# A change to a kernel

A Trainium2 kernel in raw Bass. Each change is traced through the code before it is run; then its result is given, and at the end why.

## The inputs

From the reference program:

~~~python
D_MODEL = 1024
BATCH = 1
SEQ = 256
DEPTH = 2
CTX_LEN = 256
GRID_W = 64
N_MOD = 9
D_FF = 2816
NORM_EPS = 1e-6
ATT_HEADS = 8
ATT_KV_HEADS = 2
ATT_GROUP = ATT_HEADS // ATT_KV_HEADS
ATT_HD = 128
WINDOW = 128
ATT_BLOCK = 128
ROPE_THETA = 10000.0
ML_HEADS = 4
ML_HD = 256
ML_CHUNK = 64
GDN_HEADS = 8
GDN_HD = 128
GDN_CHUNK = 64
CONV_K = 5
N_BRANCH = 3
ATT_Q_W = ATT_HEADS * ATT_HD
ATT_KV_W = ATT_KV_HEADS * ATT_HD
ML_W = ML_HEADS * ML_HD
GDN_W = GDN_HEADS * GDN_HD
IN_SPLITS = (ATT_Q_W, ATT_KV_W, ATT_KV_W, ML_W, ML_W, ML_W, ML_W, 2 * ML_HEADS, 2 * ML_HEADS,
             GDN_W, GDN_W, GDN_W, GDN_W, 2 * GDN_HEADS, 2 * GDN_HEADS, N_BRANCH * D_MODEL)
N_IN = ATT_Q_W + 2 * ATT_KV_W + 4 * ML_W + 4 * ML_HEADS + 4 * GDN_W + 4 * GDN_HEADS + N_BRANCH * D_MODEL
CTX_OUTPUT_ONLY_PARTS = (0, 3, 6, 9, 12, 15)
kernel_name = 'hybrid_gated_parallel_mixer_dit_trunk'
~~~

The reference program's inputs, by name, type and shape:

~~~text
x: float32 [1, 256, 1024]
c: float32 [1, 1024]
ctx: float32 [1, 256, 1024]
c_ctx: float32 [1024]
w_ada: float32 [2, 1024, 9216]
b_ada: float32 [2, 9216]
norm_w: float32 [2, 3, 1024]
ffn_w_gate: float32 [2, 2, 1024, 2816]
ffn_w_up: float32 [2, 2, 1024, 2816]
ffn_w_down: float32 [2, 2, 2816, 1024]
w_in: float32 [2, 1024, 12848]
attn_qk_norm: float32 [2, 2, 128]
attn_sink: float32 [2, 8]
ml_i_bias: float32 [2, 2, 4]
ml_f_bias: float32 [2, 2, 4]
ml_norm_w: float32 [2, 4, 256]
gdn_conv_w: float32 [2, 3, 5, 1024]
gdn_a_log: float32 [2, 2, 8]
gdn_dt_bias: float32 [2, 2, 8]
gdn_norm_w: float32 [2, 128]
w_branch: float32 [2, 3, 1024, 1024]
w_out: float32 [2, 1024, 1024]
~~~

## The kernel

This version passes the check below. Parts that the changes do not touch are left out, as marked.

~~~python
from contextlib import contextmanager
import numpy as np
import concourse.bass as bass
from concourse import mybir
F32 = mybir.dt.float32
F32R = mybir.dt.float32r
BF16 = mybir.dt.bfloat16
ALU = mybir.AluOpType
ACT = mybir.ActivationFunctionType
AX = mybir.AxisListType
P = 128
DEPTH, D, DFF, NMOD = 2, 1024, 2816, 9
KT = D // P
FT = DFF // P
CTX, SEQ = 256, 256
T = CTX + SEQ
# ... lines 17 to 22 left out
GH = 8
CONV_K = 5
# ... lines 25 to 35 left out
LEVELS = (1, 2, 4, 8, 16, 32, 64)
# ... lines 37 to 43 left out
    def __init__(self, sem, per, times, credit=0):
        self.sem, self.per, self.times, self.credit = sem, per, times, credit
    def n(self, run, turn, j):
        return turn * self.per + (run * self.times * self.per + j + 1 + self.credit)
class Chain:
    def __init__(self, eng, sem):
        self.eng, self.sem, self.count, self.turn = eng, sem, 0, None
# ... lines 51 to 71 left out
def weight_jobs(w_gates, w_gate, w_up, w_down, w_in, w_branch, w_out):
    jobs = {}
    for step in STEPS:
# ... lines 75 to 81 left out
        elif kind == "gates":
            jobs[step] = [Job(1, [(w_gates[l], 0, KT, P * j, 0) for j in range(2)])]
        elif kind == "gdn":
            jobs[step] = [Job(GH, [(w_in[l], 0, KT, OFF[c], P) for c in (9, 10, 11, 12)])]
        elif kind == "mlstm":
            jobs[step] = [Job(MH, [(w_in[l], 0, KT, OFF[c] + P * t, MT * P) for c in (3, 4, 5, 6) for t in range(MT)])]
        elif kind == "attn":
# ... lines 89 to 91 left out
        elif kind == "merge":
# ... lines 93 to 96 left out
        elif kind == "out":
# ... lines 98 to 101 left out
def trunk_kernel(nc, tokens, smalls, consts, levels, w_ada, w_gates, w_gate, w_up, w_down, w_in, w_branch,
# ... lines 103 to 106 left out
    def place(name, shape, dt, where=None):
        size = int(np.prod(shape[1:])) * (2 if dt == BF16 else 4)
# ... lines 109 to 114 left out
    H = place("H", [P, KT * T], F32)
# ... lines 116 to 135 left out
    sq = place("sq", [P, KT, T], F32, a)
    rms = place("rms", [P, T], F32, a)
# ... lines 138 to 161 left out
    PAD = CONV_K // 2
# ... lines 163 to 171 left out
    conv_w = place("conv_w", [P, 3 * CONV_K], F32, a)
# ... lines 173 to 179 left out
    inv = place("inv", [P, 2, NB, P], F32, a)
    inv_t = place("inv_t", [P, 2, NB, P], F32, a)
    prod = place("prod", [P, 2, NB, P], F32, a)
# ... lines 183 to 214 left out
    bank = [nc.alloc_psum_tensor(f"bank{i}", [P, 512], F32) for i in range(8)]
    def event(name, per, times, credit=0):
        return Event(nc.alloc_semaphore(name), per, times, credit)
# ... lines 218 to 235 left out
    nmul_done = event("nmul_done", KT, 1)
    nmod_done = event("nmod_done", KT, 1)
    xn_ready = event("xn_ready", KT, 1)
# ... lines 239 to 242 left out
    gate_act = event("gate_act", 6, 1)
    gate_dve = event("gate_dve", 3, 1)
    gate_pe = event("gate_pe", 2, 1)
    pad_zeroed = event("pad_zeroed", 1, 1)
    conv_filled = event("conv_filled", 3, GH, credit=1)
    conv_done = event("conv_done", 3, GH, credit=3)
    conv_silu = event("conv_silu", 3, GH)
    g_filled = event("g_filled", 1, GH)
    g_gate_done = event("g_gate_done", 1, GH)
    qk_sq = event("qk_sq", 2, GH)
    qk_ss = event("qk_ss", 2, GH)
    qk_var = event("qk_var", 2, GH)
    qk_rms = event("qk_rms", 2, GH)
    qk_ready = event("qk_ready", 2, GH)
    tok_t = event("tok_t", 2, GH)
    tok_ready = event("tok_ready", 2, GH)
    kk_done = event("kk_done", 2, GH)
    pick_ready = event("pick_ready", 2, GH)
    gam_row = event("gam_row", 2, GH)
    exp_gam = event("exp_gam", 2, GH)
    arg_ready = event("arg_ready", 2, GH)
    decay_done = event("decay_done", 2, GH)
    l_ready = event("l_ready", 2, GH)
    l_turned = event("l_turned", 2, GH)
    a_ready = event("a_ready", 2, GH)
    inv0_ready = event("inv0_ready", 2, GH)
    inv0_turned = event("inv0_turned", 2, GH)
    inv0_copied = event("inv0_copied", 2, GH)
    NL = len(LEVELS) - 1
# ... lines 272 to 279 stand in the diff
    v_new_done = event("v_new_done", 2 * NB, GH)
    v_new_ready = event("v_new_ready", 2 * NB, GH)
    ds_done = event("ds_done", 2 * (NB - 1), GH)
    state_ready = event("state_ready", 2 * (NB - 1), GH)
    o_done = event("o_done", 2, GH)
    o_first = event("o_first", 1, GH)
    o_both = event("o_both", 1, GH)
    o_sq = event("o_sq", 1, GH)
    o_ss = event("o_ss", 1, GH)
    o_var = event("o_var", 1, GH)
    o_rms = event("o_rms", 1, GH)
    head_done = event("head_done", 1, GH, credit=1)
    m_filled = event("m_filled", 8, MH, credit=8)
    m_vt = event("m_vt", MT, MH)
    m_vt_ready = event("m_vt_ready", MT, MH, credit=MT)
    m_picked = event("m_picked", 2, MH)
    m_kq = event("m_kq", 3, MH)
    m_rows = event("m_rows", 2, MH)
    m_arg = event("m_arg", 2, MH)
    m_exp = event("m_exp", 2, MH)
    m_weighted = event("m_weighted", 2, MH)
    m_num = event("m_num", 2, MH)
    m_abs = event("m_abs", 2, MH)
    m_added = event("m_added", 2, MH, credit=2)
    m_sq = event("m_sq", 1, MH)
    m_ss = event("m_ss", 1, MH)
# ... lines 306 to 359 left out
    def joined(d, sb):
        out = []
        for t0, t1, _ in sorted(reach(d, sb)):
# ... lines 363 to 381 left out
    def _(sp):
# ... lines 383 to 385 left out
        sp.dma_start(H[:, :].rearrange("p (k t) -> p k t", k=KT),
# ... lines 387 to 394 left out
        def load(u, turn_units, i, unit):
            w, row, kn, col, step = unit
# ... lines 397 to 404 left out
        for step in STEPS:
            for n, job in enumerate(jobs[step]):
                u0, m = first_unit[step, n], len(job.units)
                start = 0
                if job.turns == 1 or u0 < 4:
                    for j, unit in enumerate(job.units):
                        load(u0 + j, m, 0, unit)
                    start = 1
                if start < job.turns:
                    with sp.Fori(start, job.turns) as i:
                        for j, unit in enumerate(job.units):
                            load(u0 + j, m, i, unit)
        sp.wait_ge(stream_ready.sem, stream_ready.n(len([s for s in STEPS if s[0] == "norm"]) - 1, 0, KT - 1))
        sp.dma_start(out.rearrange("(k p) t -> p k t", p=P),
                     H[:, :].rearrange("p (k t) -> p k t", k=KT)[:, :, CTX:T]).then_inc(out_done, 16)
        sp.wait_ge(out_done, 16)
    @blk.gpsimd
    def _(pool):
        def split(u, turn_units, i, kn):
# ... lines 424 to 432 left out
            nc.gpsimd.tensor_tensor(w_lo[:, u % 2, 0:n], raw[:, u % 4, 0:n], w_hi[:, u % 2, 0:n].bitcast(F32),
                                    ALU.subtract).then_inc(split_done, 1)
        def split_job(step, n, start=0):
            job, u0 = jobs[step][n], first_unit[step, n]
            m = len(job.units)
            if job.turns == 1 or u0 < 2:
                for j, unit in enumerate(job.units):
                    split(u0 + j, m, 0, unit[2])
                start = 1
            if start < job.turns:
                with pool.Fori(start, job.turns) as i:
                    for j, unit in enumerate(job.units):
                        split(u0 + j, m, i, unit[2])
# ... lines 446 to 459 left out
        for step in STEPS:
            kind, l, p = step
            if kind == "gdn":
# ... lines 463 to 465 left out
                with pool.Fori(0, GH - 1) as h:
# ... lines 467 to 470 left out
                    level_blocks(l, h, range(1, NL))
                level_blocks(l, GH - 1, range(NL))
# ... lines 473 to 476 left out
    def _(pe):
        mm = nc.tensor.matmul
        def unit(u, i, m, kn, dst, hi, lo, start=True, stop=True, rows=None):
            rows = range(kn) if rows is None else rows
            if rows[0] == 0:
                pe.wait_ge(split_done, m * i + (u + 1))
            for k in rows:
                wh, wl = w_hi[:, u % 2, P * k:P * k + P], w_lo[:, u % 2, P * k:P * k + P]
                mm(dst, wh, hi(k), start=start and k == 0, stop=False)
                mm(dst, wh, lo(k), start=False, stop=False)
                last = mm(dst, wl, hi(k), start=False, stop=stop and k == kn - 1)
            if rows[-1] == kn - 1:
                last.then_inc(unit_done, 1)
        def xh(k):
            return xn_hi[:, k, :]
        def xl(k):
            return xn_lo[:, k, :]
        def ada():
            pe.wait_ge(dma_small, 64)
            pe.wait_ge(cond_done.sem, 1)
            for l in range(DEPTH):
                for n in range(NMOD * 2):
                    g = l * NMOD * 2 + n
                    pe.wait_ge(dma_wide[g % NWIDE], 16 * (g // NWIDE + 1))
                    for k in range(KT):
                        last = mm(bank[l][0:ADA_M, :], cond_at[:, k, ADA_M - 2 - 2 * n:2 * ADA_M - 2 - 2 * n],
                                  wide[g % NWIDE][:, k, :], start=n == 0 and k == 0,
                                  stop=n == NMOD * 2 - 1 and k == KT - 1)
                    last.then_inc(ada_done.sem, 1)
            for l in range(DEPTH):
                pe.wait_ge(ada_copied.sem, ada_copied.n(0, 0, l))
                for t in range(4):
                    last = nc.tensor.transpose(bank[2 + l][:, ADA_M * t:ADA_M * t + ADA_M],
                                               ada_rows[0:ADA_M, l, P * t:P * t + P], ident[0:ADA_M, 0:ADA_M])
                last.then_inc(ada_turned.sem, 1)
        def norm(l, j):
            r = norm_run(l, j)
            for k in range(KT):
                pe.wait_ge(sq_done.sem, sq_done.n(r, 0, k))
                last = mm(bank[7][:, :], ones, sq[:, k, :], start=k == 0, stop=k == KT - 1)
            last.then_inc(ss_done.sem, 1)
# ... lines 518 to 529 stand in the diff
            with pe.Fori(0, 2) as i:
                for j in range(4):
                    pe.wait_ge(res_done.sem, res_done.n(r, i, j - 2))
                    for c, (k0, kn) in enumerate(DOWN_CUTS):
                        unit(u0 + 3 * j + c, i, 12, kn, bank[4 + j % 2][:, :],
                             lambda k: hid_hi[:, T * (k0 + k):T * (k0 + k) + T],
                             lambda k: hid_lo[:, T * (k0 + k):T * (k0 + k) + T],
                             start=c == 0, stop=c == 2)
        def gates(step, l):
# ... lines 539 to 546 stand in the diff
            last.then_inc(gate_pe.sem, 1)
            for b in range(NB):
                last = nc.tensor.transpose(bank[3][:, P * b:P * b + P], rows_m[:, P * b:P * b + P], ident)
            last.then_inc(gate_pe.sem, 1)
        def gdn_project(l, h, j, u, i, rows=range(KT)):
            if rows[0] == 0:
                if j == 0:
                    pe.wait_ge(conv_filled.sem, conv_filled.n(l, h, -1))
                elif j == 1:
                    pe.wait_ge(g_filled.sem, g_filled.n(l, h, -1))
                else:
                    pe.wait_ge(conv_filled.sem, conv_filled.n(l, h, j - 2))
            unit(u + j, i, 4, KT, bank[j % 2][:, :], xh, xl, rows=rows)
        def gdn_squares(l, h):
            for j in range(2):
                pe.wait_ge(qk_sq.sem, qk_sq.n(l, h, j))
                mm(bank[2 + j][:, :], ones, conv[:, j, :], start=True, stop=True).then_inc(qk_ss.sem, 1)
        def gdn_head(l, h, u0, more):
            q_t, k_t, v_t = qk_n[:, 0, :], qk_n[:, 1, :], qkv[:, 2, :]
            def blocks(b):
                return slice(P * b, P * b + P)
            def project(j, k0, k1):
                if more:
                    gdn_project(l, h + 1, j, u0 + 4, h, range(k0, k1))
            pe.wait_ge(qk_ready.sem, qk_ready.n(l, h, 0))
            for b in range(NB):
                last = nc.tensor.transpose(bank[3][:, blocks(b)], k_t[:, blocks(b)], ident)
            last.then_inc(tok_t.sem, 1)
            for d in range(2):
                pe.wait_ge(pick_ready.sem, pick_ready.n(l, h, d))
                mm(bank[4 + 2 * d][:, :], pick[:, d, :], rows_m[:, :], start=True,
# ... lines 578 to 580 left out
            for b in range(NB):
                last = nc.tensor.transpose(bank[2][:, blocks(b)], v_t[:, blocks(b)], ident)
            last.then_inc(tok_t.sem, 1)
            pe.wait_ge(qk_ready.sem, qk_ready.n(l, h, 1))
            for j, x in enumerate((k_t, q_t)):
                pe.wait_ge(tok_ready.sem, tok_ready.n(l, h, j))
                for b in range(NB):
                    last = mm(bank[3 - j][:, blocks(b)], k_t[:, blocks(b)], x[:, blocks(b)], start=True, stop=True)
                last.then_inc(kk_done.sem, 1)
                if j == 0:
                    project(0, 0, 4)
            for d in range(2):
                pe.wait_ge(l_ready.sem, l_ready.n(l, h, d))
                for b in range(NB):
                    last = nc.tensor.transpose(bank[5 + 2 * d][:, blocks(b)], prod[:, d, b, :], ident)
                last.then_inc(l_turned.sem, 1)
            project(0, 4, KT)
            project(1, 0, KT)
            for d in range(2):
                pe.wait_ge(inv0_ready.sem, inv0_ready.n(l, h, d))
                for b in range(NB):
                    last = nc.tensor.transpose(bank[4 + 2 * d][:, blocks(b)], inv[:, d, b, :], ident)
                last.then_inc(inv0_turned.sem, 1)
            for v in range(NL):
                for d in range(2):
                    j = 2 * v + d
                    pe.wait_ge(block_ready.sem, block_ready.n(l, h, j))
# ... lines 608 to 640 stand in the diff
                        mm(bank[4 + 2 * d][:, 0:P], k_t[:, blocks(b)], state[:, d, :], start=True,
                           stop=True).then_inc(ks_done.sem, 1)
                if i > 0:
                    project(3, i - 1, i)
                for d in range(2):
                    b = scan_order(d)[i]
                    if i > 0:
                        mm(bank[5 + 2 * d][:, blocks(b)], state[:, d, :], q_dec[:, d, b, :], start=True, stop=False)
                    pe.wait_ge(resid_ready.sem, resid_ready.n(l, h, 2 * i + d))
                    mm(bank[4 + 2 * d][:, P:2 * P], inv_t[:, d, b, :], resid[:, d, :], start=True,
                       stop=True).then_inc(v_new_done.sem, 1)
                if i == NB - 1:
                    project(3, 3, 5)
                for d in range(2):
                    b = scan_order(d)[i]
                    pe.wait_ge(v_new_ready.sem, v_new_ready.n(l, h, 2 * i + d))
                    if i < NB - 1:
                        mm(bank[4 + 2 * d][:, 2 * P:3 * P], k_end[:, d, b, :], v_new[:, d, :], start=True,
                           stop=True).then_inc(ds_done.sem, 1)
                    last = mm(bank[5 + 2 * d][:, blocks(b)], v_new[:, d, :], p_t[:, d, b, :], start=i == 0,
                              stop=True)
                    if i == NB - 1:
                        last.then_inc(o_done.sem, 1)
            project(3, 5, KT)
            pe.wait_ge(o_sq.sem, o_sq.n(l, h, 0))
            mm(bank[2][:, :], ones, prod[:, 0, :, :].rearrange("p b t -> p (b t)"), start=True,
# ... lines 667 to 673 stand in the diff
            with pe.Fori(0, GH - 1) as h:
                gdn_head(l, h, u0, True)
            gdn_head(l, GH - 1, u0, False)
        def mlstm_project(l, h, j, u0, m=8):
            pe.wait_ge(m_filled.sem, m_filled.n(l, h, j - 2))
            unit(u0 + j, h, m, KT, bank[j % 2][:, :], xh, xl)
        def mlstm_head(l, h, u0, more):
            def project(*js):
                for j in js if more else ():
                    pe.wait_ge(m_filled.sem, m_filled.n(l, h + 1, j - 2))
                    unit(u0 + 8 + j, h, 8, KT, bank[j % 2][:, :], xh, xl)
            pe.wait_ge(m_filled.sem, m_filled.n(l, h, 5))
            pe.wait_ge(m_head.sem, m_head.n(l, h, -1))
            for v in range(MT):
                for b in range(NB):
                    last = nc.tensor.transpose(bank[5 + v][:, P * b:P * b + P],
                                               m_qkv[:, 2, v, P * b:P * b + P], ident)
                last.then_inc(m_vt.sem, 1)
            for sb in range(NB):
                dst, c0, t0 = kq_view(sb)
                for v in range(MT):
                    last = mm(dst[:, c0:c0 + T - t0], m_qkv[:, 1, v, P * sb:P * sb + P], m_qkv[:, 0, v, t0:T],
                              start=v == 0, stop=v == MT - 1)
                if sb != 2:
                    last.then_inc(m_kq.sem, 1)
            project(0)
            for d in range(2):
# ... lines 701 to 705 left out
                mm(bank[5][:, :], m_pick[:, d, :], rows_m[:, :], start=True, stop=True)
                mm(bank[6][:, :], m_pick[0:64, d, :], rows_n[0:64, :], start=True, stop=True).then_inc(m_rows.sem, 1)
                project(*((1,) if d == 0 else (3, 4)))
                pe.wait_ge(m_weighted.sem, m_weighted.n(l, h, d))
                for n in range(1 + MT):
                    dst = bank[7] if n == 0 else bank[4 + n]
                    for i, sb in enumerate(by_reach(d)):
                        w = ones if n == 0 else m_vtok[:, sb, P * (n - 1):P * n]
                        for c0, c1 in joined(d, sb):
                            last = mm(dst[:, c0:c1], w, m_w[:, sb, c0:c1], start=i == 0, stop=i == NB - 1)
# ... lines 716 to 718 left out
            for v in range(MT):
                last = mm(bank[5][:, :], ones, m_tmp[:, v, :], start=v == 0, stop=v == MT - 1)
# ... lines 721 to 729 left out
        def attn_group(l, g, u0):
            def mean_square(j):
# ... lines 732 to 734 left out
                mm(bank[3][:, :], ones, t_sq[:, j % 2, :], start=True, stop=True).then_inc(t_ss.sem, 1)
            def rotary_partner(j):
# ... lines 737 to 739 left out
                mm(bank[4][:, 0:SEQ], rot, t_raw[:, 0 if j == 0 else j + 1, CTX:T], start=True,
                   stop=True).then_inc(t_turned.sem, 1)
            for j in range(NU):
                pe.wait_ge(t_filled.sem, t_filled.n(l, g, j - 2))
                unit(u0 + j, 0, 0, KT, bank[j % 2][:, :], xh, xl)
                if j == 1:
                    mean_square(0)
                elif j == 2:
# ... lines 748 to 752 left out
                elif j > 2:
# ... lines 754 to 761 left out
            def score(n):
                b, q = divmod(n, AG)
# ... lines 764 to 766 left out
                mm(bank[5 + n % 2][:, 0:keys], t_raw[:, 2 + q, P * b:P * b + P], t_raw[:, 0, 0:keys],
                   start=True, stop=True).then_inc(t_scored.sem, 1)
            def blend(b):
# ... lines 770 to 773 left out
                for k in range(kb):
                    last = mm(bank[7][:, :], t_vtok[:, k, :], t_pt[:, b % 2, k, :], start=k == 0, stop=k == kb - 1)
# ... lines 776 to 778 left out
            for n in range(n_first(l), NQ):
                b, q = divmod(n, AG)
# ... lines 781 to 796 left out
        def merge(step, l, p):
            u0, r = first_unit[step, 0], merge_run[step]
            pe.wait_ge(*branch_whole(l, p))
            with pe.Fori(0, KT // 2) as i:
                for j in range(2):
                    pe.wait_ge(b_done.sem, b_done.n(r, i, j - 2))
                    unit(u0 + 2 * j, i, 4, KT, bank[2 * j][:, :], xh, xl)
                    unit(u0 + 2 * j + 1, i, 4, KT, bank[2 * j + 1][:, :], yh, yl)
# ... lines 805 to 809 left out
        def project_out(step, l):
            u0 = first_unit[step, 0]
            pe.wait_ge(y_split.sem, y_split.n(l, 0, KT - 1))
            with pe.Fori(0, 2) as i:
                for j in range(4):
                    pe.wait_ge(out_res.sem, out_res.n(l, i, j - 2))
                    unit(u0 + j, i, 4, KT, bank[4 + j % 2][:, :], yh, yl)
        ada()
        for step in STEPS:
# ... lines 819 to 821 left out
            elif kind == "ffn":
                ffn(step, l, p)
            elif kind == "gates":
                gates(step, l)
            elif kind == "gdn":
                gdn(step, l)
            elif kind == "mlstm":
                mlstm(step, l)
            elif kind == "attn":
                attn(step, l)
            elif kind == "merge":
                merge(step, l, p)
            elif kind == "out":
                project_out(step, l)
    @blk.scalar
    def _(act):
# ... lines 838 to 845 left out
        def norm(l, j):
            r = norm_run(l, j)
            for k in range(KT):
                if r > 0:
                    act.wait_ge(stream_ready.sem, stream_ready.n(r - 1, 0, k))
                nc.scalar.activation(sq[:, k, :], H[:, T * k:T * k + T], ACT.Square).then_inc(sq_done.sem, 1)
            log_exp_tables()
            act.wait_ge(ss_done.sem, ss_done.n(r, 0, 0))
            inv_root(rms[:, :], bank[7][:, :], 1.0 / D, (r, 0), (rvar_done, 0), rms_done)
            for k in range(KT):
                act.wait_ge(nmul_done.sem, nmul_done.n(r, 0, k))
                for c, (a0, a1) in enumerate(HALVES):
                    last = nc.scalar.activation(sq[:, k, a0:a1], sq[:, k, a0:a1], ACT.Identity,
# ... lines 859 to 868 left out
        def gates(step, l):
# ... lines 870 to 873 left out
            A(gate_a[64:P, :], bank[0][64:P, :], ACT.Sigmoid).then_inc(gate_act.sem, 1)
            A(coef[:, :], sml[:, s0 + S_ALOG:s0 + S_ALOG + 1], ACT.Exp).then_inc(gate_act.sem, 1)
            act.wait_ge(gate_dve.sem, gate_dve.n(l, 0, 0))
            A(sofp[:, :], zed[:, :], ACT.Abs).then_inc(gate_act.sem, 1)
            act.wait_ge(gate_act.sem, gate_act.n(l, 0, 2))
            A(sofp[:, :], sofp[:, :], ACT.Exp, scale=-1.0).then_inc(gate_act.sem, 1)
            act.wait_ge(gate_act.sem, gate_act.n(l, 0, 3))
            A(sofp[:, :], sofp[:, :], ACT.Ln, bias=1.0).then_inc(gate_act.sem, 1)
            act.wait_ge(gate_dve.sem, gate_dve.n(l, 0, 2))
            A(col_b[:, :, :], col_g[:, :, 64:P], ACT.Exp).then_inc(gate_act.sem, 1)
# ... lines 884 to 902 left out
                inv_root(conv[:, j, :], bank[2 + j][:, :], 1.0, (l, h), (qk_var, j), qk_rms)
        def gdn_head(l, h, u0, more):
            A = nc.scalar.activation
            def by_block(x):
                return x.rearrange("p (b t) -> p b t", b=NB)
            def fill(j):
                if more:
                    gdn_fill(l, h + 1, j, h * 4 + (u0 + 4 + j + 1))
            act.wait_ge(tok_t.sem, tok_t.n(l, h, 0))
            A(k_tok[:, :, :], by_block(bank[3][:, :]), ACT.Copy).then_inc(tok_ready.sem, 1)
            for d in range(2):
                act.wait_ge(gam_row.sem, gam_row.n(l, h, d))
                A(inv_t[:, d, :, :], by_block(bank[4 + 2 * d][:, :]), ACT.Exp).then_inc(exp_gam.sem, 1)
            act.wait_ge(tok_t.sem, tok_t.n(l, h, 1))
            A(v_tok[:, :, :], by_block(bank[2][:, :]), ACT.Copy).then_inc(tok_ready.sem, 1)
            for d in range(2):
                act.wait_ge(arg_ready.sem, arg_ready.n(l, h, d))
                A(decay[:, d, :, :], decay[:, d, :, :], ACT.Exp).then_inc(decay_done.sem, 1)
            fill(0)
            fill(1)
            for d in range(2):
                act.wait_ge(inv0_turned.sem, inv0_turned.n(l, h, d))
                A(inv_t[:, d, :, :], by_block(bank[4 + 2 * d][:, :]), ACT.Copy).then_inc(inv0_copied.sem, 1)
            for v in range(NL):
                for d in range(2):
                    act.wait_ge(prod_done.sem, prod_done.n(l, h, 2 * v + d))
# ... lines 929 to 935 stand in the diff
                    if more:
                        gdn_silu(l, h + 1, 1)
                        gdn_square(l, h + 1, 1)
                    act.wait_ge(g_filled.sem, g_filled.n(l, h, 0))
                    act.wait_ge(head_done.sem, head_done.n(l, h, -1))
                    silu(g_gate[:, :], g_raw[:, :]).then_inc(g_gate_done.sem, 1)
                if v == 4:
                    if more:
                        gdn_silu(l, h + 1, 2)
                    log_exp_tables()
            if more:
                gdn_root(l, h + 1)
            for j in range(2 * NB):
                d = j % 2
                act.wait_ge(v_new_done.sem, v_new_done.n(l, h, j))
                A(v_new[:, d, :], bank[4 + 2 * d][:, P:2 * P], ACT.Copy).then_inc(v_new_ready.sem, 1)
            act.wait_ge(o_done.sem, o_done.n(l, h, 0))
            A(o_sum, bank[5][:, :], ACT.Copy).then_inc(o_first.sem, 1)
            act.wait_ge(o_both.sem, o_both.n(l, h, 0))
            A(prod[:, 0, :, :], by_block(o_sum), ACT.Square).then_inc(o_sq.sem, 1)
            fill(3)
            act.wait_ge(o_ss.sem, o_ss.n(l, h, 0))
            inv_root(prod[:, 1, :, :], by_block(bank[2][:, :]), 1.0 / P, (l, h), (o_var, 0), o_rms)
        def gdn(step, l):
            u0 = first_unit[step, 0]
            act.wait_ge(pad_zeroed.sem, pad_zeroed.n(l, 0, 0))
# ... lines 962 to 972 left out
        def mlstm_head(l, h, u0, more):
# ... lines 974 to 981 left out
            def refill(*js):
                for j in js if more else ():
# ... lines 984 to 1017 left out
            if more:
# ... lines 1019 to 1026 left out
        def attn_group(l, g, u0):
# ... lines 1028 to 1034 left out
            for j in range(NU):
# ... lines 1036 to 1045 left out
                elif j == 2:
# ... lines 1047 to 1049 left out
                elif j > 2:
                    root(j - 2)
            root(AG)
            def exps(n):
                b, q = divmod(n, AG)
# ... lines 1055 to 1061 left out
            for n in range(n_first(l), NQ):
                b, q = divmod(n, AG)
# ... lines 1064 to 1095 left out
        for step in STEPS:
# ... lines 1097 to 1099 left out
            elif kind == "ffn":
                ffn(step, l, p)
            elif kind == "gates":
                gates(step, l)
            elif kind == "gdn":
                gdn(step, l)
            elif kind == "mlstm":
                mlstm(step, l)
            elif kind == "attn":
                attn(step, l)
            elif kind == "merge":
                merge(step, l, p)
    @blk.vector
    def _(dve):
        step_of = Chain(dve, dve_step)
        V = nc.vector
        def modulation():
            V.memset(cond_at[:, :, :].rearrange("p k c -> p (k c)"), 0.0).then_inc(cond_zeroed.sem, 1)
            dve.wait_ge(dma_small, 64)
            step_of(V.tensor_copy(lev[:, :], lev_f[:, :]))
            for l in range(DEPTH):
                dve.wait_ge(ada_done.sem, ada_done.n(0, 0, (l + 1) * NMOD * 2 - 1))
                V.tensor_copy(ada_rows[0:ADA_M, l, :], bank[l][0:ADA_M, :]).then_inc(ada_copied.sem, 1)
            for l in range(DEPTH):
                dve.wait_ge(ada_turned.sem, ada_turned.n(0, 0, l))
                b = sml[:, l * S_LAYER + S_BADA:l * S_LAYER + S_BADA + NMOD * KT].rearrange(
                    "p (n t) -> p n t", t=4)
                for c in range(2):
                    turned = bank[2 + l][:, 0:4 * ADA_M].rearrange("p (t n c) -> p n t c", t=4, c=2)[:, :, :, c]
                    step_of(V.tensor_tensor(mod[:, l, :, :].rearrange("p (n t) c -> p n t c", t=4)[:, :, :, c],
                                            turned, b, ALU.add))
                for j in range(3):
                    w = sml[:, l * S_LAYER + S_NORM + KT * j:l * S_LAYER + S_NORM + KT * (j + 1)].unsqueeze(2)
                    step_of(V.scalar_tensor_tensor(
                        out=nscale[:, l, j, :, :], in0=mod[:, l, (3 * j + 1) * KT:(3 * j + 2) * KT, :], scalar=1.0,
                        in1=w.to_broadcast([P, KT, 2]), op0=ALU.add, op1=ALU.mult))
                    step_of(V.tensor_scalar(rgate[:, l, j, :, :], mod[:, l, (3 * j + 2) * KT:(3 * j + 3) * KT, :],
                                            1.0 if j == 1 else 0.5, None, ALU.mult))
            V.memset(eps_col[:, :], EPS).then_inc(mod_done.sem, 1)
            dve.wait_ge(mod_done.sem, 1)
# ... lines 1140 to 1148 stand in the diff
                                ALU.subtract).then_inc(xn_ready.sem, 1)
        def residual(n, i, l, j, src):
            at_n = (i * 4 + n) * T
            for c, (a0, a1) in enumerate(HALVES):
                h = H[:, bass.ds(at_n + a0, a1 - a0)] if not isinstance(i, int) else H[:, at_n + a0:at_n + a1]
                last = V.scalar_tensor_tensor(out=h, in0=src[:, a0:a1], scalar=rgate[:, l, j, i * 4 + n, c:c + 1],
                                              in1=h, op0=ALU.mult, op1=ALU.add)
            return last
        def ffn(step, l, p):
            r, u0 = 2 * l + p, first_unit[step, 0]
            with step_of.turns(0, FT // 2, 4) as i:
                for j in range(2):
                    dve.wait_ge(silu_done.sem, silu_done.n(r, i, j))
                    dve.wait_ge(unit_done, i * 4 + (u0 + 2 * j + 2))
                    step_of(V.tensor_tensor(hid[:, j, :], silu_g[:, j, :], bank[2 * j + 1][:, :], ALU.mult))
                    hi = hid_hi[:, bass.ds((i * 2 + j) * T, T)]
                    lo = hid_lo[:, bass.ds((i * 2 + j) * T, T)]
                    step_of(V.tensor_copy(hi, hid[:, j, :]))
                    V.tensor_tensor(lo, hid[:, j, :], hi.bitcast(F32), ALU.subtract).then_inc(hid_ready.sem, 1)
            u0 = first_unit[step, 1]
            dve.wait_ge(hid_ready.sem, hid_ready.n(r, FT // 2 - 1, 1))
            for i in range(2):
                for n in range(4):
                    dve.wait_ge(unit_done, i * 12 + (u0 + 3 * n + 3))
                    residual(n, i, l, 2 * p, bank[4 + n % 2]).then_inc(res_done.sem, 1)
            signal_stream(l, p)
# ... lines 1175 to 1178 left out
        def gates(step, l):
# ... lines 1180 to 1182 left out
            def scan(dst, src, rows, reverse, length, reset, op0, op1, data0):
                prev = None
                for n, t0 in enumerate(range(0, T, length)):
# ... lines 1186 to 1188 left out
                    views = [x[rows, cut][:, ::-1] if reverse else x[rows, cut] for x in (dst, data0, src)]
                    step_of(V.tensor_tensor_scan(views[0], views[1], views[2], prev, op0, op1))
                    e = t0 if reverse else t0 + length - 1
                    prev = dst[rows, e:e + 1]
            step_of(V.memset(unit_row[:, :], 1.0))
            dve.wait_ge(unit_done, u0 + 2)
            V.tensor_scalar(zed[:, :], bank[1][:, :], col(S_BB), col(S_SGN), ALU.add,
                            ALU.mult).then_inc(gate_dve.sem, 1)
            dve.wait_ge(gate_act.sem, gate_act.n(l, 0, 4))
# ... lines 1198 to 1203 left out
            step_of(V.tensor_tensor(gate_a[0:64, :], gate_a[0:64, :], cum[0:64, :], ALU.subtract))
# ... lines 1205 to 1208 left out
            V.scalar_tensor_tensor(out=rows_n[0:64, :], in0=cum[0:64, :], scalar=-1.0, in1=run_max[0:64, :],
                                   op0=ALU.mult, op1=ALU.subtract).then_inc(gate_dve.sem, 1)
# ... lines 1211 to 1215 left out
            c.then_inc(gate_dve.sem, 1)
            dve.wait_ge(gate_act.sem, gate_act.n(l, 0, 5))
            step_of(V.scalar_tensor_tensor(out=col_b[:, :, :], in0=col_b[:, :, :], scalar=-1.0,
                                           in1=col_a[:, :, 64:P], op0=ALU.mult, op1=ALU.mult))
        def gdn_conv_w(l, h):
            w0 = l * S_LAYER + S_CONV
            step_of(V.tensor_copy(conv_w[:, :], sml[:, bass.ds(h * (3 * CONV_K) + w0, 3 * CONV_K)]))
        def gdn_tap(l, h, n):
            j, k = divmod(n, CONV_K)
            acc = conv[:, j, :].rearrange("p (s t) -> p s t", s=2)
            tap, src = conv_w[:, n:n + 1], padded[:, j, :, k:k + CTX]
            if k == 0:
                dve.wait_ge(conv_filled.sem, conv_filled.n(l, h, j))
                if j == 2:
                    dve.wait_ge(conv_silu.sem, conv_silu.n(l, h, -1))
                step_of(V.tensor_scalar(acc, src, tap, None, ALU.mult))
            else:
                ins = V.scalar_tensor_tensor(out=acc, in0=src, scalar=tap, in1=acc, op0=ALU.mult, op1=ALU.add)
                if k < CONV_K - 1:
                    step_of(ins)
                else:
                    ins.then_inc(conv_done.sem, 1)
# ... lines 1238 to 1252 left out
        def gdn_head(l, h, more):
            s0 = l * S_LAYER
            q_t = qk_n[:, 0, :]
            def b4(x):
                return x.rearrange("p (b t) -> p b t", b=NB)
            def spread(x):
                return x.unsqueeze(2).to_broadcast([P, NB, P])
            for d in range(2):
                dve.wait_ge(exp_gam.sem, exp_gam.n(l, h, d))
                if d == 0:
                    dve.wait_ge(head_done.sem, head_done.n(l, h, -1))
                for b in range(NB):
                    last = V.scalar_tensor_tensor(
                        out=decay[:, d, b, :], in0=bank[4 + 2 * d][:, P * b:P * b + P],
                        scalar=lane_col[:, d, 0, b:b + 1], in1=con[:, C_MIN + P * d:C_MIN + P * d + P],
                        op0=ALU.subtract, op1=ALU.min)
                last.then_inc(arg_ready.sem, 1)
            for d in range(2):
                dve.wait_ge(kk_done.sem, kk_done.n(l, h, 0))
                dve.wait_ge(decay_done.sem, decay_done.n(l, h, d))
                V.tensor_tensor(prod[:, d, :, :], b4(bank[3][:, :]), decay[:, d, :, :], ALU.mult).then_inc(
                    l_ready.sem, 1)
            for d in range(2):
                e = chunk_end(d)
                dve.wait_ge(kk_done.sem, kk_done.n(l, h, 1))
                step_of(V.tensor_tensor(p_t[:, d, :, :], b4(bank[2][:, :]), decay[:, d, :, :], ALU.mult))
                step_of(V.tensor_copy(end_col[:, d, 0, :].unsqueeze(2), decay[:, d, :, e:e + 1]))
                step_of(V.tensor_copy(end_col[:, d, 1, :].unsqueeze(2), inv_t[:, d, :, e:e + 1]))
                step_of(V.tensor_tensor(q_dec[:, d, :, :], b4(q_t), inv_t[:, d, :, :], ALU.mult))
            for d in range(2):
                dve.wait_ge(l_turned.sem, l_turned.n(l, h, d))
                V.tensor_tensor(a_mat[:, d, :, :], b4(bank[5 + 2 * d][:, :]), spread(lane_col[:, d, 1, :]),
                                ALU.mult).then_inc(a_ready.sem, 1)
                dve.wait_ge(a_ready.sem, a_ready.n(l, h, d))
                m = lev[:, d * len(LEVELS) * P:(d * len(LEVELS) + 1) * P].unsqueeze(1).to_broadcast([P, NB, P])
# ... lines 1288 to 1312 stand in the diff
                    if i == 0:
                        dve.wait_ge(lane_ready.sem, lane_ready.n(l, h, d))
                        V.tensor_copy(resid[:, d, :], v_beta[:, d, b, :]).then_inc(resid_ready.sem, 1)
                    else:
                        dve.wait_ge(ks_done.sem, ks_done.n(l, h, 2 * (i - 1) + d))
                        V.scalar_tensor_tensor(
                            out=resid[:, d, :], in0=bank[4 + 2 * d][:, 0:P], scalar=lane_col[:, d, 2, b:b + 1],
                            in1=v_beta[:, d, b, :], op0=ALU.mult, op1=ALU.add).then_inc(resid_ready.sem, 1)
                if i < NB - 1:
                    for d in range(2):
                        b = scan_order(d)[i]
                        dve.wait_ge(ds_done.sem, ds_done.n(l, h, 2 * i + d))
                        if i == 0:
                            V.tensor_copy(state[:, d, :], bank[4 + 2 * d][:, 2 * P:3 * P]).then_inc(
                                state_ready.sem, 1)
                        else:
                            V.scalar_tensor_tensor(
                                out=state[:, d, :], in0=state[:, d, :], scalar=end_col[:, d, 1, b:b + 1],
                                in1=bank[4 + 2 * d][:, 2 * P:3 * P], op0=ALU.mult,
                                op1=ALU.add).then_inc(state_ready.sem, 1)
            dve.wait_ge(o_done.sem, o_done.n(l, h, 1))
            dve.wait_ge(o_first.sem, o_first.n(l, h, 0))
            V.tensor_tensor(o_sum, o_sum, bank[7][:, :], ALU.add).then_inc(o_both.sem, 1)
            if more:
                gdn_norm(l, h + 1)
            dve.wait_ge(o_rms.sem, o_rms.n(l, h, 0))
            step_of(V.tensor_tensor(b4(o_sum), b4(o_sum), prod[:, 1, :, :], ALU.mult))
# ... lines 1340 to 1345 left out
            V.tensor_tensor(lo, o_sum, hi.bitcast(F32), ALU.subtract).then_inc(head_done.sem, 1)
        def gdn(step, l):
            V.memset(padded[:, :, :, :].rearrange("p a b c -> p (a b c)"), 0.0).then_inc(pad_zeroed.sem, 1)
            dve.wait_ge(pad_zeroed.sem, pad_zeroed.n(l, 0, 0))
            gdn_conv_w(l, 0)
            for n in range(3 * CONV_K):
                gdn_tap(l, 0, n)
# ... lines 1353 to 1356 left out
        def mlstm_head(l, h, u0):
# ... lines 1358 to 1391 left out
            for v in range(MT):
# ... lines 1393 to 1397 left out
                last = V.tensor_tensor(lo, m_h[:, v, :], hi.bitcast(F32), ALU.subtract)
# ... lines 1399 to 1402 left out
        def attn_group(l, g, u0):
# ... lines 1404 to 1416 left out
            def split_o(b):
# ... lines 1418 to 1421 left out
                V.tensor_tensor(lo, t_o[:, :, :], hi.bitcast(F32), ALU.subtract).then_inc(t_osplit.sem, 1)
            def row_max(n):
                b, q = divmod(n, AG)
# ... lines 1425 to 1440 left out
            for n in range(n_first(l), NQ):
                b, q = divmod(n, AG)
# ... lines 1443 to 1470 left out
        def project_out(step, l):
            u0 = first_unit[step, 0]
            dve.wait_ge(b_done.sem, b_done.n(max(r for s, r in merge_run.items() if s[1] == l), KT // 2 - 1, 1))
            for k in range(KT):
                cut = slice(T * k, T * k + T)
                step_of(V.tensor_copy(y_hi[:, cut], y_sum[:, cut]))
                V.tensor_tensor(y_lo[:, cut], y_sum[:, cut], y_hi[:, cut].bitcast(F32),
                                ALU.subtract).then_inc(y_split.sem, 1)
# ... lines 1479 to 1486 left out
        for step in STEPS:
# ... lines 1488 to 1490 left out
            elif kind == "ffn":
                ffn(step, l, p)
            elif kind == "gates":
                gates(step, l)
            elif kind == "gdn":
                gdn(step, l)
            elif kind == "mlstm":
                mlstm(step, l)
            elif kind == "attn":
                attn(step, l)
            elif kind == "merge":
                merge(step, l, p)
            elif kind == "out":
                project_out(step, l)
    block.__exit__(None, None, None)
def _layout(**inputs):
# ... lines 1507 to 1512 left out
    for l in range(DEPTH):
# ... lines 1514 to 1516 left out
        s[:, S_CONV:S_CONV + 3 * GH * CONV_K] = a["gdn_conv_w"][l].reshape(3, CONV_K, GH, P).transpose(
# ... lines 1518 to 1554 left out
    inv = (f(10000.0) ** (-np.arange(quarter, dtype=f) / f(quarter))).astype(f)
    tok = np.arange(SEQ)
    for i in range(P):
        pos = (tok // 64 if i < half else tok % 64).astype(f)
        ang = pos * inv[i % quarter]
# ... lines 1560 to 1587 left out
~~~

## The check

Each version is built for the chip and then run in the instruction-level simulator with its race detector on. The run must end, and the outputs must be finite and agree with the reference within bounds. A version can fail by a data race, a semaphore race, a deadlock, NaN or inf, wrong values, a read of memory that it has not written, or a refusal by the build. The simulator fills memory that was never written with NaN and refuses most reads of bytes that still belong to an earlier tile. The race detector takes semaphore waits and drains, with what follows from them, as order. Queue order serves between TensorE's matmuls and transposes, except in the row-tile case below; on another engine it does not order a compute instruction's write after an earlier compute instruction's read, whatever the distance. It also counts as data races, when nothing orders them, two engines on one PSUM bank and 32-partition quadrant, reads included; two matmuls from different row tiles of one tiling mode into one bank and quadrant; and two Pool instructions in which different Q7 cores both read or both write the same 16 partitions, the cores being counted from each operand's start partition. A wait on an engine's compute instruction covers its earlier compute instructions. Most reads of SBUF or PSUM bytes last written under another tensor's name are refused, padding included.

## Change 1, to the kernel above

~~~diff
--- before.py
+++ after.py
@@ -272,8 +272,10 @@
     block_ready = event("block_ready", 2 * NL, GH)
     prod_done = event("prod_done", 2 * NL, GH)
     prod_ready = event("prod_ready", 2 * NL, GH)
-    corr_done = event("corr_done", 2 * NL, GH)
-    inv_ready = event("inv_ready", 2 * NL, GH)
+    corr_t_done = event("corr_t_done", 2 * NL, GH)
+    corr_done = event("corr_done", 2 * (NL - 1), GH)
+    inv_t_ready = event("inv_t_ready", 2 * NL, GH)
+    inv_ready = event("inv_ready", 2 * (NL - 1), GH)
     lane_ready = event("lane_ready", 2, GH)
     ks_done = event("ks_done", 2 * (NB - 1), GH)
     resid_ready = event("resid_ready", 2 * NB, GH)
@@ -518,12 +520,15 @@
         def ffn(step, l, p):
             r = 2 * l + p
             u0, nr = first_unit[step, 0], norm_run(l, 2 * p)
-            for k in range(KT):
-                pe.wait_ge(xn_ready.sem, xn_ready.n(nr, 0, k))
             with pe.Fori(0, FT // 2) as i:
                 for j in range(2):
                     pe.wait_ge(hid_ready.sem, hid_ready.n(r, i, j - 2))
-                    unit(u0 + 2 * j, i, 4, KT, bank[2 * j][:, :], xh, xl)
+                    if j == 0:
+                        for k in range(KT):
+                            pe.wait_ge(xn_ready.sem, xn_ready.n(nr, 0, k))
+                            unit(u0, i, 4, KT, bank[0][:, :], xh, xl, rows=(k,))
+                    else:
+                        unit(u0 + 2, i, 4, KT, bank[2][:, :], xh, xl)
                     unit(u0 + 2 * j + 1, i, 4, KT, bank[2 * j + 1][:, :], xh, xl)
             u0 = first_unit[step, 1]
             pe.wait_ge(hid_ready.sem, hid_ready.n(r, FT // 2 - 1, 1))
@@ -539,8 +544,12 @@
             u0 = first_unit[step, 0]
             for k in range(KT):
                 pe.wait_ge(xn_ready.sem, xn_ready.n(norm_run(l, 1), 0, k))
-            for j in range(2):
-                unit(u0 + j, 0, 2, KT, bank[j][:, :], xh, xl)
+                unit(u0, 0, 2, KT, bank[0][:, :], xh, xl, rows=(k,))
+            unit(u0 + 1, 0, 2, KT, bank[1][:, :], xh, xl)
+            pe.wait_ge(gate_act.sem, gate_act.n(l, 0, 0))
+            gdn_project(l, 0, 0, u0 + 2, 0)
+            pe.wait_ge(gate_dve.sem, gate_dve.n(l, 0, 0))
+            gdn_project(l, 0, 1, u0 + 2, 0)
             pe.wait_ge(gate_dve.sem, gate_dve.n(l, 0, 1))
             for b in range(NB):
                 last = nc.tensor.transpose(bank[2][:, P * b:P * b + P], gate_a[:, P * b:P * b + P], ident)
@@ -608,33 +617,36 @@
                     if v == 0:
                         pe.wait_ge(inv0_copied.sem, inv0_copied.n(l, h, d))
                     else:
-                        pe.wait_ge(inv_ready.sem, inv_ready.n(l, h, j - 2))
+                        pe.wait_ge(inv_t_ready.sem, inv_t_ready.n(l, h, j - 2))
                     for b in range(NB):
                         last = mm(bank[4 + 2 * d][:, blocks(b)], decay[:, d, b, :], inv_t[:, d, b, :],
                                   start=True, stop=True)
                     last.then_inc(prod_done.sem, 1)
                 if v == 0:
                     project(2, 0, 4)
-                elif v == 4 and more:
+                elif v == NL - 1 and more:
                     gdn_squares(l, h + 1)
                 for d in range(2):
                     j = 2 * v + d
                     pe.wait_ge(prod_ready.sem, prod_ready.n(l, h, j))
+                    if v > 0:
+                        pe.wait_ge(inv_ready.sem, inv_ready.n(l, h, j - 2))
                     for b in range(NB):
                         last = mm(bank[5 + 2 * d][:, blocks(b)], inv[:, d, b, :], prod[:, d, b, :],
                                   start=True, stop=True)
+                    last.then_inc(corr_t_done.sem, 1)
                     if v < NL - 1:
                         for b in range(NB):
-                            last = mm(bank[4 + 2 * d][:, blocks(b)], prod[:, d, b, :], inv[:, d, b, :],
+                            last = mm(bank[2 + d][:, blocks(b)], prod[:, d, b, :], inv[:, d, b, :],
                                       start=True, stop=True)
-                    last.then_inc(corr_done.sem, 1)
+                        last.then_inc(corr_done.sem, 1)
                 if v == 0:
                     project(2, 4, KT)
             for i in range(NB):
                 for d in range(2):
                     b = scan_order(d)[i]
                     if i == 0 and d == 0:
-                        pe.wait_ge(inv_ready.sem, inv_ready.n(l, h, 2 * NL - 1))
+                        pe.wait_ge(inv_t_ready.sem, inv_t_ready.n(l, h, 2 * NL - 1))
                         pe.wait_ge(lane_ready.sem, lane_ready.n(l, h, 1))
                     elif i > 0:
                         pe.wait_ge(state_ready.sem, state_ready.n(l, h, 2 * (i - 1) + d))
@@ -667,7 +679,7 @@
                stop=True).then_inc(o_ss.sem, 1)
         def gdn(step, l):
             u0 = first_unit[step, 0]
-            for j in range(4):
+            for j in (2, 3):
                 gdn_project(l, 0, j, u0, 0)
             pe.wait_ge(gate_dve.sem, gate_dve.n(l, 0, 2))
             gdn_squares(l, 0)
@@ -929,7 +941,7 @@
                     A(prod[:, d, :, :], by_block(bank[4 + 2 * d][:, :]), ACT.Copy).then_inc(prod_ready.sem, 1)
                 if v == 0:
                     fill(2)
-                if v == 2 and more:
+                if v == 1 and more:
                     gdn_silu(l, h + 1, 0)
                     gdn_square(l, h + 1, 0)
                 if v == 3:
@@ -1140,9 +1152,13 @@
         def norm(l, j):
             r = norm_run(l, j)
             dve.wait_ge(rms_done.sem, rms_done.n(r, 0, 0))
-            for k in range(KT):
-                V.tensor_tensor(sq[:, k, :], H[:, T * k:T * k + T], rms[:, :], ALU.mult).then_inc(nmul_done.sem, 1)
-            for k in range(KT):
+            for k in range(KT + 2):
+                if k < KT:
+                    V.tensor_tensor(sq[:, k, :], H[:, T * k:T * k + T], rms[:, :],
+                                    ALU.mult).then_inc(nmul_done.sem, 1)
+                if k < 2:
+                    continue
+                k -= 2
                 dve.wait_ge(nmod_done.sem, nmod_done.n(r, 0, k))
                 step_of(V.tensor_copy(xn_hi[:, k, :], sq[:, k, :]))
                 V.tensor_tensor(xn_lo[:, k, :], sq[:, k, :], xn_hi[:, k, :].bitcast(F32),
@@ -1288,25 +1304,32 @@
                 step_of(V.tensor_tensor(inv[:, d, :, :], a_mat[:, d, :, :], m, ALU.mult))
                 V.tensor_tensor(inv[:, d, :, :], ident.unsqueeze(1).to_broadcast([P, NB, P]), inv[:, d, :, :],
                                 ALU.subtract).then_inc(inv0_ready.sem, 1)
+            if more:
+                gdn_conv_w(l, h + 1)
+                for n in range(CONV_K):
+                    gdn_tap(l, h + 1, n)
             for d in range(2):
                 dve.wait_ge(tok_ready.sem, tok_ready.n(l, h, 1))
                 step_of(V.tensor_tensor(k_end[:, d, :, :], k_tok[:, :, :], spread(end_col[:, d, 0, :]), ALU.mult))
                 V.tensor_tensor(v_beta[:, d, :, :], v_tok[:, :, :], spread(lane_col[:, d, 1, :]),
                                 ALU.mult).then_inc(lane_ready.sem, 1)
-            if more:
-                gdn_conv_w(l, h + 1)
-            for j in range(2 * NL):
-                v, d = divmod(j, 2)
-                dve.wait_ge(corr_done.sem, corr_done.n(l, h, j))
-                if j < 2:
-                    dve.wait_ge(inv0_copied.sem, inv0_copied.n(l, h, d))
-                if v < NL - 1:
-                    V.tensor_tensor(inv[:, d, :, :], inv[:, d, :, :], b4(bank[4 + 2 * d][:, :]), ALU.subtract)
-                V.tensor_tensor(inv_t[:, d, :, :], inv_t[:, d, :, :], b4(bank[5 + 2 * d][:, :]),
-                                ALU.subtract).then_inc(inv_ready.sem, 1)
-                for n in (2 * j, 2 * j + 1):
-                    if more and n < 3 * CONV_K:
-                        gdn_tap(l, h + 1, n)
+            n = CONV_K
+            for v in range(NL):
+                for d in range(2):
+                    j = 2 * v + d
+                    dve.wait_ge(corr_t_done.sem, corr_t_done.n(l, h, j))
+                    if v == 0:
+                        dve.wait_ge(inv0_copied.sem, inv0_copied.n(l, h, d))
+                    V.tensor_tensor(inv_t[:, d, :, :], inv_t[:, d, :, :], b4(bank[5 + 2 * d][:, :]),
+                                    ALU.subtract).then_inc(inv_t_ready.sem, 1)
+                    if v < NL - 1:
+                        dve.wait_ge(corr_done.sem, corr_done.n(l, h, j))
+                        V.tensor_tensor(inv[:, d, :, :], inv[:, d, :, :], b4(bank[2 + d][:, :]),
+                                        ALU.subtract).then_inc(inv_ready.sem, 1)
+                    for _ in range(2 if d == 1 and v in (1, 2) else 1):
+                        if more and n < 3 * CONV_K:
+                            gdn_tap(l, h + 1, n)
+                            n += 1
             for i in range(NB):
                 for d in range(2):
                     b = scan_order(d)[i]
~~~

### Trace

1. Hunks, in order.
- Events: `corr_done`/`inv_ready` split into `corr_t_done`, `inv_t_ready` (2*NL) and `corr_done`, `inv_ready` (2*(NL-1)). NL = 6, so 12 and 10 per head.
- PE `ffn`: the `xn_ready` waits move inside the Fori, one per row of the first unit, bank 0.
- PE `gates`: bank 0 by rows; projections j = 0, 1 of head 0 move here, banks 0 and 1, units u0+2 and u0+3.
- PE `gdn_head`: squares move to v = 5, corr goes to bank[2+d], waits are renamed.
- PE `gdn`: only j = 2, 3 remain.
- ACT: silu and square of conv 0 move to v = 1.
- DVE `norm`: multiply and split are interleaved with lag 2.
- DVE `gdn_head`: `gdn_conv_w` and five taps move ahead of the lane work; inv_t is updated before inv; the taps are respread.

2. Counts. Per head, `corr_t_done` gets one increment for each v, d: 12. `corr_done` gets 2 for each v = 0..4: 10. `inv_t_ready` gets 12 and `inv_ready` 10. `per` agrees with each, so n(l, h, j) counts correctly across heads. The final wait is `inv_t_ready.n(l, h, 2 * NL - 1)`, j = 11, which exists. The largest `inv_ready` index waited for is j-2 = 9, which exists.

3. `ffn`. `unit(u0, i, 4, KT, bank[0]..., rows=(k,))` waits for `split_done` only when rows[0]==0, uses start only at k = 0, stop at k = 7, and increments at row 7. Trips i = 1..10 repeat `xn_ready` waits already met, which is harmless. Bank 0 keeps its `hid_ready` wait ahead of the k loop. It closes there.

4. `norm` on DVE. k = 0, 1 multiply only; k = 2 multiplies row 2 and then splits row 0; k = 8, 9 split rows 6 and 7. ACT handles row k after `nmul_done` k. DVE waits for `nmod_done` 0 after issuing multiplies 0..2, so there is no cycle. The buffers are separate rows of sq, and the row being split is read after its own `nmod_done`.

5. `gates`. Unit j = 0 of gdn writes bank 0 after `gate_act.n(l,0,0)`. That increment sits on the sigmoid that reads bank[0][64:P]; a wait also covers earlier ACT work. Any reader of rows 0:64 is in lines left out. Bank 1 is written after `gate_dve` 0, whose instruction reads bank[1]. For l = 0, `conv_filled.n(0,0,-1)` is 1, the credit, and `g_filled.n(0,0,-1)` is 0; for l = 1 they are 25 and 8, the totals of layer 0. Units u0+2 and u0+3 follow the two gates units if gdn is the next step, as the name `u0 + 2` supposes. Pool's lines 463-465 are left out; whether its first split waits for something later in gates cannot be seen. In `gdn`, j = 2 waits for `conv_filled` 0, which ACT supplies after it leaves gates; gates needs nothing of PE beyond the transposes that PE still issues first.

6. Early taps. Tap 0 of h+1 needs `conv_filled` 0, hence ACT `fill(0)`, hence PE project(0, 4, KT), issued after `l_turned` and before the `inv0_ready` wait. ACT reaches `fill(0)` after `decay_done`, which needs DVE's `arg_ready`, already issued. No cycle.
Tap schedule: n = 5, 6 at v = 0; 7, 8, 9 at v = 1; 10, 11, 12 at v = 2; 13, 14 at v = 3. All 15 are placed. ACT silu 0 at v = 1 needs tap 4; silu 1 at v = 3 needs tap 9; silu 2 at v = 4 needs tap 14. DVE's v = 3 taps need no ACT work beyond prod of v = 3. Tap 10 needs `fill(2)`, at ACT v = 0. No cycle.

7. inv, inv_t and prod. corr_t of level v reads inv and prod after `prod_ready` and, for v > 0, `inv_ready` j-2. DVE writes inv_t after `corr_t_done`, which covers the earlier matmul reading inv_t. DVE writes inv after `corr_done`, which covers both matmuls reading inv. ACT overwrites prod after `prod_done` of v+1, which comes after the corr matmuls of v in PE order. Sound.

8. Bank[2+d] at v = 0. Former readers: `p_t` from bank[2] and `prod` from bank[3] on DVE. Both stand ahead of `inv0_ready` in DVE order, and PE waited for that. For v = 1..4 the rewrite of bank[2+d] stands behind `inv_ready.n(l, h, j - 2)`, the very read. Closed.

9. Does the same hold for the other writer of banks 2 and 3, `gdn_squares(l, h + 1)` at v = 5? Its only wait is `qk_sq.n(l, h+1, j)`. Ahead of it, PE at v = 5 waited for `block_ready` 10, 11 and `inv_t_ready` 8, 9. The `inv_ready` 8, 9 waits come in the second d loop, after the squares.
DVE order at v = 4: inv_t(8), inv(8) reading bank[2], inv_t(9), then `dve.wait_ge(corr_done...9)` and inv(9) reading `b4(bank[2 + d])` = bank[3], increment `inv_ready` 9. `inv_t_ready` 9 covers inv(8), so bank 2 is ordered. It does not cover inv(9), which is issued later.

10. Can another edge order inv(9) before the write of bank[3]? `qk_sq` 1 comes from ACT's v = 3 block, and depends on tap 9 at DVE v = 1: earlier than inv(9). `block_ready` 11 is Pool's, whose body is left out; it builds decay from a_mat, freed by `prod_done`, and nothing printed gives it a need for inv. ACT waits only for `prod_done` in this stretch. PE's next wait, `prod_ready` 10, is after the squares. Thus `mm(bank[3][:, :], ones, conv[:, 1, :])` and DVE's read of bank[3] stand unordered, in all four quadrants. The old squares were safe because corr went to banks 4 and 6. The PSUM page of the Trainium skill wants a semaphore guard per bank and quadrant.

11. Afterwards: `gdn_root` reads banks 2, 3 after `qk_ss`, and `o_ss` writes bank 2 later, after `o_sq`, which stands behind ACT's root. No new trouble.

12. Forecast: the first fault is PE's write of bank 3 by the squares at v = 5, unordered with DVE's inv subtraction for v = 4, d = 1, on every head with `more`, starting at head 0. No certain deadlock or earlier fault was found. The remaining doubt is an unseen Pool wait that could join inv(9) to `block_ready` 11.

Verdict before the run: it fails with a data race (chance of passing: 10 in 100).

### Result

The version failed with a data race.

~~~text
PsumBankConflict: PSUM bank conflict (core 0): PE WRITE(bank3) and the earlier DVE READ(bank3) both use PSUM bank 3, partitions 0-31, and nothing orders them: the earlier instruction is DVE instruction #269 and engine PE is only synchronized with DVE instructions through #268.
Prior Instruction I-13541 : DVE TensorTensor wait:S[corr_done]>=R[DVE_tmp_13538] out=[dt.float32@inv_105_set+512:[[1024, 128], [1, 512]]] in=[dt.float32@inv_105_set+512:[[1024, 128], [1, 512]], dt.float32@bank3_set:[[512, 128], [1, 512]]] op=AluOpType.subtract  update:S[inv_ready]++1
Current Instruction I-4614 :  PE Matmult wait:S[qk_sq]>=R[PE_tmp_4611] out=[dt.float32@bank3_set:[[512, 128], [1, 512]]] in=[dt.float32@conv_91_set+512:[[1536, 128], [1, 512]], dt.float32@con_55_set+128:[[1664, 128], [1, 128]]] start_tensor_calc=True stop_tensor_calc=True tile_size=(128, 128) tile_position=(0, 0)  update:S[qk_ss]++1
~~~

## Trying a fix

Steps 9 and 10 found it. Prior I-13541, DVE #269, is inv(9), reading bank 3; current I-4614, PE, is the second squares matmul. PE knows DVE only through #268, inv_t(9). A repair can supply `inv_ready` 9 before the squares; that wait also covers bank 2.

~~~diff
--- before.py
+++ after.py
@@ -626,4 +626,5 @@
                     project(2, 0, 4)
                 elif v == NL - 1 and more:
+                    pe.wait_ge(inv_ready.sem, inv_ready.n(l, h, 2 * (NL - 1) - 1))
                     gdn_squares(l, h + 1)
                 for d in range(2):
~~~

The new wait counts ten increments of the head, the last of them on the reported bank 3 read, so both banks are released before the squares. DVE needs only `corr_done` 9 for it, which PE issued at v = 4, so no cycle arises. The later `inv_ready` waits are then already met. The count exists for every head. What remains is a second fault in a later head or layer, hidden by this stop, notably around left-out Pool and ACT lines. Chance of passing: 87 in 100.

The patched version passed the check.

The run confirms that the added `inv_ready` wait orders the squares after inv(9), and that no other fault stops the patched version, which was not run on a chip. The patch cures the fault and keeps the rest of the change. It gives up one overlap: the squares in bank 2 need only inv(8), yet now also wait for inv(9). A wait placed only before the bank 3 matmul of `gdn_squares(l, h + 1)` would order that write too; it was not run.

## Why change 1 failed

The deciding rule is the check's: two engines on one PSUM bank and 32-partition quadrant, reads included, need an order between them. Before the change the second corrections were in banks 4 and 6, and DVE's earlier reads of banks 2 and 3 preceded `inv0_ready`, which PE had waited for before the squares. The Trainium skill's PSUM page says that such an overlap raises `PSUM_COLLISION` and corrupts reads, so the results on a chip can be wrong (not run).

The trace in hindsight. The forecast before the run of the change was right, and steps 9 and 10 decided it. One clause of step 10 is false: ACT does not wait only for `prod_done` in that stretch, since `gdn_silu(l, h + 1, 2)` at v = 4 needs tap 14, as step 6 says. Tap 14 is issued at DVE v = 3, before inv(9), so the conclusion stands.

Step 8 names only DVE's former readers of banks 2 and 3; ACT's `k_tok` and `v_tok` copies read them too, earlier.

Step 10 rested on Pool's left-out body. The result settles that doubt: no unseen wait joined inv(9) to the squares. Step 5 left open Pool's first splits and the unseen readers of bank 0; the patched version passes with that code unchanged, so neither fails the check.

To carry over. When a PSUM result moves to another bank, list every access to the new bank and its quadrants through its new lifetime, the writing engine's own included, and check that each is ordered against the other engines' reads and writes of the moved result, by waits or drains and what follows from them; when one semaphore is split in two, check which of the two halves covers that read.
